# A change to a kernel

A Trainium2 kernel in raw Bass. Each change is traced through the code before it is run; then its result is given, and at the end why.

## The inputs

From the reference program:

~~~python
D_MODEL = 1024
BATCH = 1
SEQ = 512
DEPTH = 2
HEAD_DIM = 64
D_MIX = D_MODEL
D_FF = 2816
PLE_DIM = 256
ROPE_THETA = 10000.0
LN_EPS = 1e-5
RMS_EPS = 1e-6
NEG_INF = -1e30
LOG_FLOOR = 1e-30
ATTN_QBLK = 128
NSA_WIDTH = D_MIX // 4
NSA_HEADS = NSA_WIDTH // HEAD_DIM
NSA_KV = 1
CMP_LEN = 32
CMP_STRIDE = 16
CMP_HID = 256
SEL_BLOCK = 64
SEL_TOPN = 16
SEL_FORCE = 1e4
NSA_WINDOW = 512
NSA_QBLK = SEL_BLOCK
SWA_WIDTH = D_MIX // 4
SWA_HEADS = SWA_WIDTH // HEAD_DIM
SWA_KV = 2
SWA_WINDOW = 128
HGRN_WIDTH = D_MIX // 2
HGRN_HEADS = 4
HGRN_DIM = HGRN_WIDTH // HGRN_HEADS
HGRN_CHUNK = 64
N_IN = (NSA_WIDTH + 6 * NSA_KV * HEAD_DIM + 3 * NSA_HEADS
        + SWA_WIDTH + 2 * SWA_KV * HEAD_DIM + 4 * HGRN_WIDTH)
kernel_name = 'hybrid_nsa_swa_hgrn2_macaron_deepnorm'
_drawn_inputs = setup_inputs
def setup_inputs(seed: int = 0) -> dict:
    key = jax.random.key(seed)
    ks = jax.random.split(key, 20)
    f32 = jnp.float32
    beta = (8.0 * DEPTH) ** -0.25
    def nrm(k, shape, scale):
        return jax.random.normal(k, shape, f32) * scale
    return {
        'x': nrm(ks[0], (BATCH, SEQ, D_MODEL), 1.0),
        'p': nrm(ks[1], (DEPTH, BATCH, SEQ, PLE_DIM), 1.0),
        'ln_g': 1.0 + nrm(ks[2], (DEPTH, 3, D_MODEL), 0.02),
        'ln_b': nrm(ks[3], (DEPTH, 3, D_MODEL), 0.02),
        'ffn_w_gu': nrm(ks[4], (DEPTH, 2, D_MODEL, 2 * D_FF), D_MODEL ** -0.5),
        'ffn_w_down': nrm(ks[5], (DEPTH, 2, D_FF, D_MODEL), beta * D_FF ** -0.5),
        'w_in': nrm(ks[6], (DEPTH, D_MODEL, N_IN), D_MODEL ** -0.5),
        'w_out': nrm(ks[7], (DEPTH, D_MIX, D_MODEL), beta * D_MIX ** -0.5),
        'cmp_pos': nrm(ks[8], (DEPTH, CMP_LEN, HEAD_DIM), 0.1),
        'cmp_k_w1': nrm(ks[9], (DEPTH, CMP_LEN * HEAD_DIM, CMP_HID), (CMP_LEN * HEAD_DIM) ** -0.5),
        'cmp_k_w2': nrm(ks[10], (DEPTH, CMP_HID, HEAD_DIM), CMP_HID ** -0.5),
        'cmp_v_w1': nrm(ks[11], (DEPTH, CMP_LEN * HEAD_DIM, CMP_HID), (CMP_LEN * HEAD_DIM) ** -0.5),
        'cmp_v_w2': nrm(ks[12], (DEPTH, CMP_HID, HEAD_DIM), CMP_HID ** -0.5),
        'swa_sinks': nrm(ks[13], (DEPTH, SWA_HEADS), 0.5),
        'hgrn_lb_raw': nrm(ks[14], (DEPTH, HGRN_WIDTH), 0.1),
        'hgrn_norm_g': 1.0 + nrm(ks[15], (DEPTH, HGRN_WIDTH), 0.02),
        'ple_w': nrm(ks[16], (DEPTH, PLE_DIM, D_MODEL), beta * PLE_DIM ** -0.5),
        'ple_gate_w': nrm(ks[17], (DEPTH, D_MODEL, D_MODEL), D_MODEL ** -0.5),
        'ple_gate_b': nrm(ks[18], (DEPTH, D_MODEL), 0.02),
    }
def setup_inputs(seed=0):
    import zlib
    import numpy as np
    out = dict(_drawn_inputs(seed))
    spreads = {}
    factors = {'cmp_pos': 7.947,
     'cmp_k_w1': 4.628,
     'cmp_k_w2': 4.836,
     'swa_sinks': 8.0,
     'hgrn_lb_raw': 4.548,
     'hgrn_norm_g': 8.0,
     'ple_gate_b': 8.0}
    for name, (base, spread) in spreads.items():
        noise = np.random.default_rng([zlib.crc32(name.encode()), seed]).standard_normal(out[name].shape)
        drawn = base * np.exp(spread * noise) if base else spread * noise
        out[name] = __import__('jax').numpy.asarray(drawn.astype(out[name].dtype))
    for name, factor in factors.items():
        out[name] = (out[name] * factor).astype(out[name].dtype)
    return out
~~~

## The kernel

This version passes the check below. Parts that the changes do not touch are left out, as marked.

~~~python
from contextlib import ExitStack
import numpy as np
import concourse.bass as bass
from concourse import mybir
F32 = mybir.dt.float32
F32R = mybir.dt.float32r
ALU = mybir.AluOpType
ACT = mybir.ActivationFunctionType
AX = mybir.AxisListType
P = 128
D_MODEL, SEQ, DEPTH, D_FF, PLE_DIM = 1024, 512, 2, 2816, 256
HEAD_DIM, NSA_HEADS, SWA_HEADS, HGRN_HEADS = 64, 4, 4, 4
CMP_LEN, CMP_STRIDE, CMP_HID = 32, 16, 256
N_CMP = (SEQ - CMP_LEN) // CMP_STRIDE + 1
DT = D_MODEL // P
FT = D_FF // P
QT = SEQ // P
PT_ = PLE_DIM // P
KT = DT
# ... lines 20 to 25 left out
RAW, SPLIT = 3, 4
SBUF_BEGIN, SBUF_END = 16512, 229344
LEVELS, FINE = 7, 4
T_Q, T_CMP, T_KK, T_VV, T_GATE, T_SQ, T_SK, T_SV, T_HQ, T_HF, T_HI, T_HG = 0, 2, 3, 4, 5, 6, 8, 9, 10, 14, 18, 22
# ... lines 30 to 61 left out
def build(nc, x, p, ln_g, ln_b, ffn_w_gu, ffn_w_down, w_in, w_out, cmp_pos, cmp_k_w1, cmp_k_w2, cmp_v_w1,
          cmp_v_w2, swa_sinks, hgrn_lb_raw, hgrn_norm_g, ple_w, ple_gate_w, ple_gate_b, consts_d, rope_d, out):
    with ExitStack() as whole:
# ... lines 65 to 70 left out
        ps = whole.enter_context(nc.psum_tensor("banks", [P, 8, 512], F32))
        low = [SBUF_BEGIN]
        ident = place(low, "ident", [P, P])
        mean_w = place(low, "mean_w", [P, P])
        mask_r = place(low, "mask_r", [P, C_HG - C_MASK], F32R)
        ident_r = place(low, "ident_r", [P, P], F32R)
        hgp = place(low, "hgp", [P, DEPTH, 3, HGRN_HEADS])
        gbh = place(low, "gbh", [P, DEPTH * DT])
        sinks = place(low, "sinks", [P, DEPTH * SWA_HEADS])
        high = [SBUF_END - 4 * (3 * DT * SEQ + 2 * SEQ + P)]
        low[0] += (high[0] - low[0]) % (4 * P)
        raw = place(low, "w_raw", [P, RAW, KT, P])
        whi = place(low, "w_hi", [P, SPLIT, KT, P], F32R)
        wlo = place(low, "w_lo", [P, SPLIT, KT, P], F32R)
        STAGE_END = high[0]
        xhi = place(high, "xhi", [P, DT, SEQ], F32R)
        xT = place(high, "xT", [P, DT, SEQ])
        par = place(high, "par", [P, P])
        xsum = place(high, "xsum", [P, SEQ])
        shift = place(high, "shift", [P, SEQ])
        xlo = place(high, "xlo", [P, DT, SEQ], F32R)
        PG, PB, PGB, PNG, PLB = 0, 24 * DEPTH, 48 * DEPTH, 56 * DEPTH, 60 * DEPTH
        SIZE = {"y_raw": (2, 4, 2), "y_ok": (DT - 1, DT, DT - 1), "m0_mm": 1, "squared": (DT - 1, DT, DT - 1), "sq_used": DT - 1, "acc": DT - 2,
                "mean_mm": (2, 1, 2), "sq_mm": (2, 1, 2), "d2_out": (2, 1, 2), "v_out": (2, 1, 2), "r_out": (2, 1, 2),
                "scaled": (0, DT, 0), "affine": (0, DT, 0), "x_hi": (DT, 0, DT, 0), "x_lo": (DT, 0, DT, 0),
# ... lines 96 to 102 stand in the diff
                "ms_out": 4, "rs_act": 4, "o_done": 4, "pos_turned": 1, "pos_out": 1, "blk_zero": 1, "blk_done": 2,
                "rope_swap": 24, "rope_step": 6, "rope_out": 6, "swapped": 4,
                "sv_turned": 1, "sv_out": 1, "gate_turned": 1, "gates_in": 1, "hg_gated": 4, "hg_hi": 4, "hg_lo": 4,
                "cmp_mm": 8, "hid_act": 1, "hid_dve": 1, "hid_turned": 1, "hid_out": 1, "vc_zero": 1, "kc_mm": 1, "kc_out": 6,
                "sc_ready": 1, "sc_sub": 1, "sc_exp": 1, "pc_done": 1, "pct_ready": 1, "pct_out": 1,
                "half_done": DT, "s_ready": 24, "nb_ready": 24, "exp_done": 24, "p_norm": 24, "pt_ready": 24,
# ... lines 109 to 115 stand in the diff
            size = SIZE[name]
            if isinstance(size, int):
                return sems[name], size * i + n
            return sems[name], (i // len(size)) * sum(size) + sum(size[:i % len(size)]) + n
        steps = {"dve": 0, "act": 0}
        def then(eng, which, ins):
            ins.then_inc(sems[f"{which}_step"], 1)
            steps[which] += 1
            eng.wait_ge(sems[f"{which}_step"], steps[which])
        def piece_of(w, layer, k0, kt, c0, n=P):
            return w[layer].rearrange("(t p) n -> p t n", p=P)[:, k0:k0 + kt, c0:c0 + n]
        stream, split_at, first_of, cmp_at = [], [], {}, {}
        def add(src, kt, n=P, split=True, cmp=None):
# ... lines 129 to 133 left out
        for layer in range(DEPTH):
            for half in range(2):
                first_of["ffn", layer, half] = len(split_at)
# ... lines 137 to 170 left out
        def load_piece(sp, c):
            src, kt, n, _n, of_cmp = stream[c]
            if c >= RAW:
                _s, _k, _w, before, cmp = stream[c - RAW]
                if cmp is None:
                    sp.wait_ge(sems["lo_done"], before + 1)
# ... lines 177 to 188 left out
        def load_until(sp, state, c):
            while state[0] < min(c, len(stream)):
                load_piece(sp, state[0])
                state[0] += 1
        def split_hi(act, n):
            if n >= TOTAL:
                return
            c = split_at[n]
            act.wait_ge(raw_in[c % RAW], arrived(c))
            if n >= SPLIT:
                act.wait_ge(sems["mm_done"], n - SPLIT + 1)
            act.activation(part_view(whi, n), raw_view(c).rearrange("p k n -> p (k n)"), ACT.Copy).then_inc(sems["hi_done"], 1)
        def split_lo(dve, n):
            if n >= TOTAL:
                return
            dve.wait_ge(sems["hi_done"], n + 1)
            dve.tensor_tensor(part_view(wlo, n), raw_view(split_at[n]).rearrange("p k n -> p (k n)"), part_view(whi, n),
                              ALU.subtract).then_inc(sems["lo_done"], 1)
        def ahead(s):
            return (4, 5) if s == 3 else (6, 7) if s == 4 else (s + 3,)
        def three(pe, bank, w_hi, w_lo, x_hi, x_lo, first, last):
            pe.matmul(bank, w_hi, x_hi, start=first, stop=False)
            pe.matmul(bank, w_hi, x_lo, start=False, stop=False)
            return pe.matmul(bank, w_lo, x_hi, start=False, stop=last)
        def multiply(pe, n, bank, hi, lo, first=True, last=True, ks=None, ready=None, finish=True):
            kt = stream[split_at[n]][1]
            ks = range(kt) if ks is None else ks
            pe.wait_ge(sems["lo_done"], n + 1)
            slot = n % SPLIT
# ... lines 218 to 222 left out
            if finish:
                mm.then_inc(sems["mm_done"], 1)
        def multiply_first(pe, n, banks, version):
            for u in range(3):
                pe.wait_ge(sems["lo_done"], n + u + 1)
            for k in range(DT + 1):
                if k < DT:
                    pe.wait_ge(*upto("x_hi", version, k + 1))
                    for u in range(3):
                        slot = (n + u) % SPLIT
                        pe.matmul(ps[:, banks[u], :], whi[:, slot, k, :], xhi[:, k, :], start=(k == 0), stop=False)
                        pe.matmul(ps[:, banks[u], :], wlo[:, slot, k, :], xhi[:, k, :], start=False, stop=False)
                if k:
                    pe.wait_ge(*upto("x_lo", version, k))
                    for u in range(3):
                        slot = (n + u) % SPLIT
                        mm = pe.matmul(ps[:, banks[u], :], whi[:, slot, k - 1, :], xlo[:, k - 1, :], start=False, stop=(k == DT))
                        if k == DT:
                            mm.then_inc(sems["mm_done"], 1)
        HALVES = (slice(0, SEQ // 2), slice(SEQ // 2, SEQ))
        def multiply_halves(pe, n, banks, f, behind):
            for h, cols in enumerate(HALVES):
                x_hi, x_lo = ("x_hi_a", "x_hi_b")[h], ("x_lo_a", "x_lo_b")[h]
                for k in range(DT + 1):
                    if k < DT:
                        pe.wait_ge(*upto(x_hi, f, k + 1))
                        for u in range(3):
                            if h == 0 and k == 0:
                                pe.wait_ge(sems["lo_done"], n + u + 1)
                            slot, to = (n + u) % SPLIT, ps[:, banks[u], cols]
                            pe.matmul(to, whi[:, slot, k, :], xhi[:, k, cols], start=(k == 0), stop=False)
                            pe.matmul(to, wlo[:, slot, k, :], xhi[:, k, cols], start=False, stop=False)
                    if k:
                        pe.wait_ge(*upto(x_lo, f, k))
                        for u in range(3):
                            slot = (n + u) % SPLIT
                            mm = pe.matmul(ps[:, banks[u], cols], whi[:, slot, k - 1, :], xlo[:, k - 1, cols], start=False, stop=(k == DT))
                            if h == 1 and k == DT:
                                mm.then_inc(sems["mm_done"], 1)
# ... lines 262 to 279 left out
        def norm_act(act, i, version, between):
# ... lines 281 to 285 left out
            act.activation(shift[:], shift[:], ACT.Exp, scale=-0.5).then_inc(sems["r_out"], 1)
            for j in range(DT):
# ... lines 288 to 290 left out
                act.activation(xhi[:, j, :], xT[:, j, :], ACT.Identity, bias=b, scale=g).then_inc(sems["x_hi"], 1)
                act.activation(xT[:, j, :], xT[:, j, :], ACT.Identity, bias=b, scale=g).then_inc(sems["affine"], 1)
                if j == 4:
                    between()
        def x_low(dve, i, version, j):
            dve.wait_ge(*upto("affine", i, j + 1))
            dve.wait_ge(*upto("x_hi", version, j + 1))
            dve.tensor_tensor(xlo[:, j, :], xT[:, j, :], xhi[:, j, :], ALU.subtract).then_inc(sems["x_lo"], 1)
        def norm_dve(dve, i, version, eps, between=None):
# ... lines 300 to 309 left out
            dve.scalar_tensor_tensor(out=t, in0=ps[:, 7, :], scalar=eps, in1=r, op0=ALU.add, op1=ALU.subtract).then_inc(sems["v_out"], 1)
# ... lines 311 to 315 left out
            for j in range(DT):
                if j > 1:
                    dve.wait_ge(sems["dve_step"], centred[j])
                dve.tensor_tensor(xT[:, j, :], xT[:, j, :], t, ALU.mult).then_inc(sems["scaled"], 1)
# ... lines 320 to 326 left out
        def stats_act(act, i, h):
            cols, bank = HALVES[h], (6, 7)[h]
            act.wait_ge(*upto("mean_mm", i, h + 1))
            act.activation(shift[:, cols], ps[:, bank, cols], ACT.Square).then_inc(sems["d2_out"], 1)
        def root_act(act, i, h):
            cols = HALVES[h]
            act.wait_ge(*upto("v_out", i, h + 1))
            then(act, "act", act.activation(shift[:, cols], xsum[:, cols], ACT.Ln))
            act.activation(shift[:, cols], shift[:, cols], ACT.Exp, scale=-0.5).then_inc(sems["r_out"], 1)
        def tile_act(act, f, i, h, j):
            layer, which, cols = i // 3, i % 3, HALVES[h]
            scaled, x_hi, affine = (("scaled_a", "x_hi_a", "affine_a"), ("scaled_b", "x_hi_b", "affine_b"))[h]
# ... lines 339 to 341 left out
            act.activation(xhi[:, j, cols], xT[:, j, cols], ACT.Identity, bias=b, scale=g).then_inc(sems[x_hi], 1)
            act.activation(xT[:, j, cols], xT[:, j, cols], ACT.Identity, bias=b, scale=g).then_inc(sems[affine], 1)
        def variance_dve(dve, i, h, bank):
            cols = HALVES[h]
# ... lines 346 to 348 left out
            dve.scalar_tensor_tensor(out=xsum[:, cols], in0=ps[:, bank, cols], scalar=4.0 * LN_EPS, in1=shift[:, cols],
                                     op0=ALU.add, op1=ALU.subtract).then_inc(sems["v_out"], 1)
# ... lines 351 to 356 left out
        def centre_dve(dve, h, j):
            cols = HALVES[h]
            dve.tensor_tensor(xT[:, j, cols], xT[:, j, cols], ps[:, (6, 7)[h], cols], ALU.subtract).then_inc(sems["dve_step"], 1)
            steps["dve"] += 1
            return steps["dve"]
        def scale_dve(dve, h, j, centred):
            cols = HALVES[h]
            dve.wait_ge(sems["dve_step"], centred)
            dve.tensor_tensor(xT[:, j, cols], xT[:, j, cols], xsum[:, cols], ALU.mult).then_inc(sems[("scaled_a", "scaled_b")[h]], 1)
        def low_dve(dve, f, h, j):
            cols = HALVES[h]
            affine, x_hi, x_lo = (("affine_a", "x_hi_a", "x_lo_a"), ("affine_b", "x_hi_b", "x_lo_b"))[h]
            dve.wait_ge(*upto(affine, f, j + 1))
            dve.wait_ge(*upto(x_hi, f, j + 1))
            dve.tensor_tensor(xlo[:, j, cols], xT[:, j, cols], xhi[:, j, cols], ALU.subtract).then_inc(sems[x_lo], 1)
        at_f = [low[0]]
        hhi = place(at_f, "hhi", [P, FT, SEQ], F32R)
        hlo = place(at_f, "hlo", [P, FT, SEQ], F32R)
        gate = place(at_f, "gate", [P, 2, SEQ])
        prod = place(at_f, "prod", [P, 2, SEQ])
        sqsum = place(at_f, "sqsum", [P, SEQ])
        phi = place(at_f, "phi", [P, PT_, SEQ], F32R)
        plo = place(at_f, "plo", [P, PT_, SEQ], F32R)
        assert at_f[0] <= STAGE_END
        sq_f = [prod[:, 0, :], prod[:, 1, :]]
        pin = gate[:, :, :].rearrange("p a (b n) -> p (a b) n", n=PLE_DIM)
        UP = 2 * FT
        def ffn_of(layer, half):
# ... lines 385 to 391 stand in the diff
                slot = (last + part) % SPLIT
                for k in ks:
                    mm = three(pe, ps[:, bank, cols], whi[:, slot, k, :], wlo[:, slot, k, :], hhi[:, k0 + k, cols], hlo[:, k0 + k, cols],
                               k0 + k == 0, k0 + k == FT - 1)
                return mm
            for s in range(3, UP):
                q, u = s // 2, s % 2
                if q >= 2:
                    pe.wait_ge(*upto("h_done", f, q - 1))
                multiply(pe, n0 + s, 2 * (q % 2) + u, lambda k: xhi[:, k, :], lambda k: xlo[:, k, :])
            for j in range(DT - 1):
                for part, (k0, kt) in enumerate(DOWN):
# ... lines 404 to 413 left out
                    if (j, part) == (3, 0) and half:
                        pe.wait_ge(*upto("p_in", layer, 16 * QT))
                        for k in range(PT_):
                            for t in range(QT):
                                mm = pe.transpose(ps[:, 2 + k, t * P:(t + 1) * P], pin[:, t, k * P:(k + 1) * P], ident[:])
                            mm.then_inc(sems["p_turned"], 1)
            (a_, b_), sq, sq_b = HALVES, sq_f[(DT - 1) % 2], 2 if half else 3
            pe.wait_ge(*upto("y_ok", i, DT - 2))
            for part in range(3):
                pe.wait_ge(sems["lo_done"], last + part + 1)
# ... lines 424 to 434 left out
            pe.matmul(ps[:, 6, a_], mean_w[:], xT[:, DT - 1, a_], start=False, stop=True).then_inc(sems["mean_mm"], 1)
            pe.wait_ge(*upto("sq_half", f, 1))
            pe.matmul(ps[:, 7, a_], mean_w[:], sq[:, a_], start=False, stop=True).then_inc(sems["sq_mm"], 1)
            last_tile(0, 4, b_, range(3, DT)).then_inc(sems["mm_done"], 1)
            last_tile(1, 4, b_, range(DT)).then_inc(sems["mm_done"], 1)
            pe.wait_ge(*upto("v_out", i, 1))
            pe.matmul(ps[:, 7, b_], mean_w[:], xsum[:, b_], start=True, stop=False)
            last_tile(2, 4, b_, range(DOWN[2][1])).then_inc(sems["mm_done"], 1)
# ... lines 443 to 446 left out
        def second_mean(pe, f, i):
            pe.wait_ge(*upto("y_half", f, 2))
            pe.matmul(ps[:, 7, HALVES[1]], mean_w[:], xT[:, DT - 1, HALVES[1]], start=False, stop=True).then_inc(sems["mean_mm"], 1)
        def second_squares(pe, f, i, bank):
            pe.wait_ge(*upto("sq_half", f, 2))
            pe.matmul(ps[:, bank, HALVES[1]], mean_w[:], sq_f[(DT - 1) % 2][:, HALVES[1]], start=False, stop=True).then_inc(sems["sq_mm"], 1)
        def ffn_act(act, layer, half):
            f, i, version, n0 = ffn_of(layer, half)
            def silu(q):
                act.wait_ge(sems["mm_done"], n0 + 2 * q + 1)
                if q >= 2:
                    act.wait_ge(*upto("h_done", f, q - 1))
                act.activation(gate[:, q % 2, :], ps[:, 2 * (q % 2), :], ACT.Silu).then_inc(sems["gate_done"], 1)
            def hidden_hi(q):
                act.wait_ge(*upto("h_done", f, q + 1))
                act.activation(hhi[:, q, :], prod[:, q % 2, :], ACT.Copy).then_inc(sems["h_hi"], 1)
            for s in range(3, UP + 3 * DT):
# ... lines 464 to 473 left out
                if s >= UP:
# ... lines 475 to 483 left out
                    if half and (j, part) == (4, 0):
                        for k in range(PT_):
                            act.wait_ge(*upto("p_turned", layer, k + 1))
                            act.activation(phi[:, k, :], ps[:, 2 + k, :], ACT.Copy).then_inc(sems["p_hi"], 1)
            following = n0 + UP + 3 * DT
            def square(h):
# ... lines 490 to 492 left out
                act.activation(sq_f[(DT - 1) % 2][:, HALVES[h]], xT[:, DT - 1, HALVES[h]], ACT.Square).then_inc(sems["sq_half"], 1)
# ... lines 494 to 514 left out
        def ffn_dve(dve, layer, half):
            f, i, version, n0 = ffn_of(layer, half)
            def product(q):
                dve.wait_ge(*upto("gate_done", f, q + 1))
                dve.wait_ge(sems["mm_done"], n0 + 2 * q + 2)
# ... lines 520 to 526 left out
                dve.wait_ge(sems["mm_done"], n0 + UP + 3 * j + 3)
# ... lines 528 to 558 left out
                        dve.tensor_tensor(plo[:, k, :], ps[:, 2 + k, :], phi[:, k, :], ALU.subtract).then_inc(sems["p_lo"], 1)
            following, j = n0 + UP + 3 * DT, DT - 1
            def evict_half(h):
                if h == 0:
                    dve.wait_ge(*upto("half_mm", f, 1))
                else:
                    dve.wait_ge(sems["mm_done"], following)
                cols = HALVES[h]
                dve.tensor_tensor(xT[:, j, cols], xT[:, j, cols], ps[:, (5, 4)[h], cols], ALU.add).then_inc(sems["y_half"], 1)
# ... lines 568 to 613 left out
        def ffn_pool(pool, layer, half):
            i = ffn_of(layer, half)[1]
            for j in range(1, DT - 1):
# ... lines 617 to 619 left out
                pool.tensor_tensor(xsum[:], xT[:, 0, :] if j == 1 else xsum[:], xT[:, j, :], ALU.add).then_inc(sems["acc"], 1)
# ... lines 621 to 624 left out
        def ffn_sp(sp, state, layer, half):
            n0 = ffn_of(layer, half)[3]
            if half:
                load_until(sp, state, split_at[n0 + UP + 7])
                sp.wait_ge(*upto("h_done", 2 * layer + 1, FT))
                for t in range(QT):
                    sp.dma_start(pin[:, t, :], p[layer, 0, t * P:(t + 1) * P, :]).then_inc(sems["p_in"], 16)
            load_until(sp, state, split_at[n0 + UP + 3 * DT - 1] + 1)
        E_BANK, G_BANK, TURN_BANK = (0, 1, 2, 6, 7, 0, 3, 4), (3, 4, 5, 3, 4, 5, 6, 7), (0, 1, 2, 5)
        def embed_pe(pe, layer, at_, tiles):
            n, whole_ = first_of["ple", layer] + at_, PLE_ORDER[at_]
            pe.wait_ge(sems["lo_done"], n + 1)
            if at_ == 0:
                pe.wait_ge(*upto("p_lo", layer, PT_))
            hi, lo = (part_view(t, n).rearrange("p (k n) -> p k n", k=PT_) for t in (whi, wlo))
            for j in tiles:
                if j == 5:
                    pe.wait_ge(*upto("e_done", layer, 1))
                if j >= 6:
                    pe.wait_ge(*upto("e_act", layer, j - 2))
# ... lines 645 to 648 left out
            if tiles[-1] == whole_[-1]:
                mm.then_inc(sems["mm_done"], 1)
        def turn_out(pe, layer, tiles):
            for j in tiles:
                pe.wait_ge(*upto("e_done", layer, max(j + 1, 6)))
                if j >= 4:
                    pe.wait_ge(*upto("emptied", 1, j - 3))
                for t in range(QT):
                    mm = pe.transpose(ps[:, TURN_BANK[j % 4], t * P:(t + 1) * P], xT[:, j, t * P:(t + 1) * P], ident[:])
                mm.then_inc(sems["turned"], 1)
        def ple_pe(pe, layer):
            n0 = first_of["ple", layer]
            def gates_of(at_, j, need):
                pe.wait_ge(*upto("e_act" if j < 6 else "e_done", layer, need))
                multiply(pe, n0 + at_, G_BANK[j], lambda k: xhi[:, k, :], lambda k: xlo[:, k, :])
            def behind(h, k):
                if (h, k) == (0, 1):
                    embed_pe(pe, layer, 0, (1,))
                if (h, k) == (0, DT):
                    pe.wait_ge(*upto("v_out", 3 * layer + 2, 2))
                    embed_pe(pe, layer, 0, (2,))
            multiply_halves(pe, n0 + 1, (3, 4, 5), 2 * layer + 1, behind)
            embed_pe(pe, layer, 4, (3, 4, 5))
            gates_of(5, 3, 1)
            gates_of(6, 4, 2)
# ... lines 674 to 684 stand in the diff
            def sigm(j):
                act.wait_ge(sems["mm_done"], n0 + piece[j] + 1)
                if j >= 2:
                    act.wait_ge(*upto("e_done", layer, j - 1))
                act.activation(gate[:, j % 2, :], ps[:, G_BANK[j], :], ACT.Tanh, scale=0.5,
                               bias=gbh[:, DT * layer + j:DT * layer + j + 1]).then_inc(sems["e_act"], 1)
            def x_high(j):
                act.wait_ge(sems["mm_done"], n0 + 11)
                act.wait_ge(*upto("e_done", layer, max(j + 1, 6)))
                act.activation(xhi[:, j, :], xT[:, j, :], ACT.Copy).then_inc(sems["x_hi"], 1)
            for j in range(3):
                sigm(j)
                split_hi(act, n0 + 5 + j)
            split_hi(act, n0 + 8)
            for j in range(3, 6):
                sigm(j)
                split_hi(act, n0 + 6 + j)
            split_hi(act, n0 + 12)
            sigm(6)
            split_hi(act, n0 + 13)
            if layer < DEPTH - 1:
                for j in range(3):
                    x_high(j)
                sigm(7)
                for j in range(3, DT):
# ... lines 710 to 720 stand in the diff
                dve.wait_ge(*upto("e_act", layer, j + 1))
                then(dve, "dve", dve.scalar_tensor_tensor(out=prod[:, j % 2, :], in0=gate[:, j % 2, :], scalar=1.0,
                                                          in1=ps[:, E_BANK[j], :], op0=ALU.add, op1=ALU.mult))
                dve.scalar_tensor_tensor(out=xT[:, j, :], in0=prod[:, j % 2, :], scalar=0.5, in1=xT[:, j, :],
                                         op0=ALU.mult, op1=ALU.add).then_inc(sems["e_done"], 1)
            def x_lower(j):
                dve.wait_ge(*upto("x_hi", 4 * layer + 4, j + 1))
                dve.tensor_tensor(xlo[:, j, :], xT[:, j, :], xhi[:, j, :], ALU.subtract).then_inc(sems["x_lo"], 1)
            for j in range(3):
                combine(j)
                split_lo(dve, n0 + 5 + j)
            split_lo(dve, n0 + 8)
            for j in range(3, 6):
                combine(j)
                split_lo(dve, n0 + 6 + j)
            split_lo(dve, n0 + 12)
            combine(6)
            split_lo(dve, n0 + 13)
            if layer < DEPTH - 1:
                for j in range(3):
                    x_lower(j)
                combine(7)
                for j in range(3, DT):
# ... lines 744 to 750 stand in the diff
        proj = place(at_m, "proj", [P, 22, SEQ])
        lev = place(at_m, "lev", [P, 2 * LEVELS, SEQ])
        hmask = place(at_m, "hmask", [P, (FINE + 2) * P])
        reset = place(at_m, "reset", [P, SEQ])
        lsp = place(at_m, "lsp", [P, SEQ])
        lsg = place(at_m, "lsg", [P, SEQ])
        karg = place(at_m, "karg", [P, SEQ])
        logf = place(at_m, "logf", [P, SEQ])
        cum = place(at_m, "cum", [P, SEQ])
        qkd = place(at_m, "qkd", [P, 4, SEQ])
# ... lines 761 to 763 left out
        state = place(at_m, "state", [P, 2, P])
# ... lines 765 to 794 left out
        T_SK_SWAP, T_KK_SWAP = T_HQ + 2, T_HF + 2
# ... lines 796 to 798 left out
        def projected(eng, layer, tile):
            eng.wait_ge(*chunk_out(layer, ORDER.index(tile)))
# ... lines 801 to 825 left out
        def tokens(c):
            return slice(c * P, (c + 1) * P)
# ... lines 828 to 841 left out
        def in_pe(pe, layer):
            i, version, n0 = mix_of(layer)
# ... lines 844 to 945 left out
        def in_act(act, layer):
            i, version, n0 = mix_of(layer)
            def out(s):
                act.wait_ge(sems["mm_done"], n0 + s + 1)
# ... lines 950 to 1047 left out
        def in_dve(dve, layer):
            i, version, n0 = mix_of(layer)
            def out(s):
                dve.wait_ge(sems["mm_done"], n0 + s + 1)
# ... lines 1052 to 1214 left out
        def mix_sp(sp, state, layer):
            i, version, n0 = mix_of(layer)
# ... lines 1217 to 1231 left out
        SWA, SLC, WIN = range(3)
# ... lines 1233 to 1261 left out
        def scores(pe, layer, n):
# ... lines 1263 to 1272 left out
            for hh in range(2):
                qs = proj[half(hh), T_SQ + g if kind == SWA else (T_HQ + 1, T_HF + 1)[g], tokens(i)]
                if kind == SWA:
                    ks = T_SK if g == hh else T_SK_SWAP
                else:
                    ks = T_KK if kind - SLC == hh else T_KK_SWAP
# ... lines 1279 to 1304 left out
        def heads_pe(pe, layer):
            i_norm, version, n0 = mix_of(layer)
# ... lines 1307 to 1428 left out
        def heads_act(act, layer):
            i_norm, version, n0 = mix_of(layer)
# ... lines 1431 to 1434 left out
            def between(n):
                for g in HG_HI.get(n, ()):
                    act.wait_ge(sems["mm_done"], w0)
# ... lines 1438 to 1444 left out
                if n == HID_TURN:
                    act.wait_ge(*upto("hid_turned", layer, 1))
                    turned = ps[:, 7, 0:P].rearrange("p (m b n) -> p m b n", m=2, b=2)
                    act.activation(hid[:], turned[:, :, 0, :], ACT.Copy)
                    act.activation(hid_v, turned[:, :, 1:2, :].broadcast_to([P, 2, 4, 32]), ACT.Copy).then_inc(sems["hid_out"], 1)
                if n == KC_TURN:
# ... lines 1451 to 1455 left out
                    for q4 in range(4):
                        rows_ = slice(32 * q4, 32 * q4 + 32)
# ... lines 1458 to 1466 left out
            for n in range(UNITS + 4):
# ... lines 1468 to 1478 left out
                if n < UNITS:
# ... lines 1480 to 1483 left out
                    for hh in range(2):
                        e = act.activation(prob[n % 3][:, hh, 0:w_], ps[:, score_bank(n) + hh, 0:w_], ACT.Exp, scale=SCALE,
                                           bias=nb[:, n % 2, hh:hh + 1], accum_out=sums[:, n % 2, hh:hh + 1])
# ... lines 1487 to 1499 left out
        def heads_dve(dve, layer):
            i_norm, version, n0 = mix_of(layer)
            w0 = n0 + N_IN
            def between(n):
# ... lines 1504 to 1507 left out
                if n == HID_DVE:
                    dve.wait_ge(*upto("hid_act", layer, 1))
                    dve.scalar_tensor_tensor(out=hid_t, in0=hid_t, scalar=1.0, in1=ps[0:64, 5, 0:CMP_HID],
                                             op0=ALU.add, op1=ALU.mult).then_inc(sems["hid_dve"], 1)
                if n == SC_TURN:
# ... lines 1513 to 1515 left out
                    dve.tensor_tensor(p_cmp, sc, st_cmp[:, 0, :, None].broadcast_to([P, UN, NC]), ALU.subtract).then_inc(sems["sc_sub"], 1)
                if n == SC_TURN + 1:
# ... lines 1518 to 1524 left out
                    dve.tensor_tensor(p_cmp, p_cmp, st_cmp[:, 2, :, None].broadcast_to([P, UN, NC]), ALU.mult).then_inc(sems["pc_done"], 1)
            def half_out(c):
                dve.wait_ge(sems["mm_done"], w0 + c + 1)
                dve.scalar_tensor_tensor(out=xT[:, c, :], in0=xT[:, c, :], scalar=ALPHA, in1=ps[:, 7, :],
                                         op0=ALU.mult, op1=ALU.add).then_inc(sems["half_done"], 1)
# ... lines 1530 to 1543 left out
            def out_lo(g):
                dve.wait_ge(*upto("o_hi", layer, g + 1))
                j = GROUP_TILE[g]
                dve.tensor_tensor(xlo[:, j, :], ps[:, 6, :], xhi[:, j, :], ALU.subtract).then_inc(sems["o_lo"], 1)
            for n in range(UNITS + 4):
                if 0 < n < UNITS:
                    row_max(dve, layer, n)
                for g in HG_LO.get(n, ()):
                    dve.wait_ge(*upto("hg_hi", layer, g + 1))
                    dve.tensor_tensor(xlo[:, 4 + g, :], proj[:, T_HI + g, :], xhi[:, 4 + g, :], ALU.subtract).then_inc(sems["hg_lo"], 1)
# ... lines 1554 to 1562 left out
            def add(a, bank, sem):
                dve.wait_ge(sems["mm_done"], w0 + DT + a + 1)
                dve.tensor_tensor(xT[:, a, :], xT[:, a, :], ps[:, bank, :], ALU.add).then_inc(sems[sem], 1)
            def less(a, sem):
                return dve.tensor_tensor(xT[:, a, :], xT[:, a, :], shift[:], ALU.subtract).then_inc(sems[sem], 1)
# ... lines 1568 to 1571 left out
            for a in range(4):
                add(a, ATT_BANK[a], "y_raw")
                split_lo(dve, w0 + DT + 4 + a)
# ... lines 1575 to 1580 left out
            for a in range(4, DT):
                dve.wait_ge(sems["dve_step"], ready)
                add(a, ATT_BANK[a], "y_ok")
                if a < DT - 1:
                    ready = pre(a + 1)
                    split_lo(dve, w0 + 2 * DT + a - 4)
            norm_dve(dve, i_norm, version + 1, LN_EPS, lambda: split_lo(dve, w0 + 2 * DT + 3))
        def heads_pool(pool, layer):
            i = mix_of(layer)[0]
            for j in range(1, DT - 1):
                pool.wait_ge(*upto("y_ok", i, j + 1))
                if j > 1:
                    pool.wait_ge(*upto("acc", i, j - 1))
                pool.tensor_tensor(xsum[:], xT[:, 0, :] if j == 1 else xsum[:], xT[:, j, :], ALU.add).then_inc(sems["acc"], 1)
        at_s = [low[0]]
        xin = place(at_s, "xin", [P, QT, D_MODEL])
        rows = place(at_s, "rows", [P, P])
# ... lines 1598 to 1610 stand in the diff
                               (hgrn_norm_g.rearrange("l (j q) -> (l j) q", q=P), PNG, 4 * DEPTH),
                               (hgrn_lb_raw.rearrange("l (j q) -> (l j) q", q=P), PLB, 4 * DEPTH)):
                sp.dma_start(rows[r0:r0 + n, :], src).then_inc(sems["rows_in"], 16)
# ... lines 1614 to 1641 stand in the diff
            act.wait_ge(sems["lbt"], 4)
            act.activation(lbs[:, 5, :], lbs[:, 5, :], ACT.Ln).then_inc(sems["lba"], 1)
            act.wait_ge(sems["masks_in"], 16)
            act.activation(mask_r[:], masks[:], ACT.Copy)
# ... lines 1646 to 1660 stand in the diff
            r0, r1 = par[:, PLB:PLB + 4], par[:, PLB + 4:PLB + 8]
            dve.tensor_scalar(gbh[:], par[:, PGB:PGB + DT * DEPTH], 0.5, None, ALU.mult)
            dve.tensor_tensor(lbs[:, 0, :], r0, r1, ALU.max).then_inc(sems["lbt"], 1)
            dve.wait_ge(sems["lbt"], 2)
            dve.tensor_tensor(lbs[:, 1, :], r0, lbs[:, 0, :], ALU.subtract)
            dve.tensor_tensor(lbs[:, 2, :], r1, lbs[:, 0, :], ALU.subtract).then_inc(sems["lbt"], 1)
            dve.wait_ge(sems["lba"], 1)
            dve.tensor_tensor(lbs[:, 5, :], lbs[:, 3, :], lbs[:, 4, :], ALU.add).then_inc(sems["lbt"], 1)
            dve.wait_ge(sems["lba"], 2)
            dve.tensor_tensor(hgp[:, 1, 1, :], lbs[:, 1, :], lbs[:, 5, :], ALU.subtract).then_inc(sems["lbt"], 1)
            dve.tensor_tensor(hgp[:, 1, 0, :], lbs[:, 2, :], lbs[:, 5, :], ALU.subtract).then_inc(sems["lbt"], 1)
            dve.wait_ge(sems["lbt"], 6)
            dve.tensor_scalar(hgp[:, 1, 0, :], hgp[:, 1, 0, :], LN_FLOOR, None, ALU.max)
            dve.memset(hgp[:, 0, 0, :], LN_FLOOR).then_inc(sems["lbt"], 1)
            dve.wait_ge(sems["fixed"], 1)
            dve.wait_ge(sems["lbt"], 7)
# ... lines 1677 to 1691 stand in the diff
                state = [0]
                start_sp(sp, state)
                for layer in range(DEPTH):
                    ffn_sp(sp, state, layer, 0)
                    mix_sp(sp, state, layer)
                    ffn_sp(sp, state, layer, 1)
                    ple_sp(sp, state, layer)
                end_sp(sp)
            @block.gpsimd
            def _(pool):
                start_pool(pool)
                for layer in range(DEPTH):
# ... lines 1704 to 1708 left out
            def _(pe):
                start_pe(pe)
                for layer in range(DEPTH):
# ... lines 1712 to 1717 left out
            def _(act):
# ... lines 1719 to 1726 left out
            def _(dve):
# ... lines 1728 to 1750 left out
~~~

## The check

Each version is built for the chip and then run in the instruction-level simulator with its race detector on. The run must end, and the outputs must be finite and agree with the reference within bounds. A version can fail by a data race, a semaphore race, a deadlock, NaN or inf, wrong values, a read of memory that it has not written, or a refusal by the build. The simulator fills memory that was never written with NaN and refuses most reads of bytes that still belong to an earlier tile.

## Change 1, to the kernel above

~~~diff
--- before.py
+++ after.py
@@ -96,7 +96,7 @@
                 "half_mm": 1, "y_half": 2, "sq_half": 2, "scaled_a": DT, "affine_a": DT, "x_hi_a": DT, "x_lo_a": DT,
                 "scaled_b": DT, "affine_b": DT, "x_hi_b": DT, "x_lo_b": DT,
                 "gate_done": FT, "h_done": FT, "h_hi": FT, "h_lo": FT,
-                "p_in": 16 * QT, "p_turned": PT_, "p_hi": PT_, "p_lo": PT_, "e_act": DT, "e_done": DT,
+                "p_in": 16 * QT, "p_turned": PT_, "p_hi": PT_, "p_lo": PT_, "e_act": (DT, DT + 1), "e_done": (DT, DT + 1),
                 "misc_in": 16 * 3, "aux_in": 16 * 3, "rope_in": 16 * 2, "made": 4, "out_act": 15, "out_dve": 11,
                 "a0": 4, "d0": 4, "a1": 4, "d1": 4, "d2": 4, "p2": 4, "lev_exp": 8, "a2": 4, "d3": 4, "c_mm": 16, "att_done": 16,
                 "b4_mm": 17, "b4_out": 17, "st_mm": 12, "st_out": 12, "pv_done": 16, "o_raw": 4, "sq_done": 4, "ms_mm": 4,
@@ -109,7 +109,7 @@
                 "ev_act": 24, "v_done": 24, "o_hi": 4, "o_lo": 4, "turned": DT, "emptied": DT}
         sems = {name: nc.alloc_semaphore(name) for name in SIZE}
         for name in ("hi_done", "lo_done", "mm_done", "dve_step", "act_step", "ident_in", "x_in0", "x_in1", "rows_in", "masks_in", "sinks_in",
-                     "par_in", "lbt", "lba", "fixed", "stored"):
+                     "mean_in", "gate_half", "last_turned", "last_out", "par_in", "lbt", "lba", "fixed", "stored"):
             sems[name] = nc.alloc_semaphore(name)
         raw_in = [nc.alloc_semaphore(f"raw_in{k}") for k in range(RAW)]
         def upto(name, i, n):
@@ -385,7 +385,10 @@
             return 2 * layer + half, 3 * layer + 2 * half, 4 * layer + 2 * half, first_of["ffn", layer, half]
         def ffn_pe(pe, layer, half):
             f, i, version, n0 = ffn_of(layer, half)
-            multiply_first(pe, n0, (0, 1, 2), version)
+            if f:
+                multiply_first(pe, n0, (0, 1, 2), version)
+            else:
+                pe.wait_ge(*upto("emptied", 0, DT))
             last = n0 + UP + 3 * (DT - 1)
             def last_tile(part, bank, cols, ks):
                 k0 = DOWN[part][0]
@@ -674,11 +677,33 @@
             gates_of(7, 5, 3)
             embed_pe(pe, layer, 8, (6, 7))
             gates_of(9, 6, 4)
-            if layer == DEPTH - 1:
+            if layer < DEPTH - 1:
+                gates_of(10, 7, 5)
+            else:
                 turn_out(pe, layer, (0, 1, 2, 3))
-            gates_of(10, 7, 5)
-            if layer == DEPTH - 1:
-                turn_out(pe, layer, (4, 5, 6, 7))
+                last_gate(pe, layer)
+                turn_out(pe, layer, (4, 5, 6))
+                turn_last(pe, layer, 1)
+        LAST_BANK, LAST_TURN = (7, 6), (5, 7)
+        def last_gate(pe, layer):
+            n = first_of["ple", layer] + 10
+            slot = n % SPLIT
+            pe.wait_ge(sems["lo_done"], n + 1)
+            for h, cols in enumerate(HALVES):
+                pe.wait_ge(*(upto("e_act", layer, 7) if h else upto("e_done", layer, 5)))
+                for k in range(DT):
+                    mm = three(pe, ps[:, LAST_BANK[h], cols], whi[:, slot, k, :], wlo[:, slot, k, :], xhi[:, k, cols], xlo[:, k, cols],
+                               k == 0, k == DT - 1)
+                    if (h, k) == (1, 4):
+                        turn_last(pe, layer, 0)
+                mm.then_inc(sems["mm_done" if h else "gate_half"], 1)
+        def turn_last(pe, layer, h):
+            pe.wait_ge(*upto("e_done", layer, DT + h))
+            if h == 0:
+                pe.wait_ge(*upto("emptied", 1, 4))
+            for t in (2 * h, 2 * h + 1):
+                mm = pe.transpose(ps[:, LAST_TURN[h], tokens(t)], xT[:, DT - 1, tokens(t)], ident[:])
+            mm.then_inc(sems["last_turned"], 1)
         def ple_act(act, layer):
             n0 = first_of["ple", layer]
             piece = (1, 2, 3, 5, 6, 7, 9, 10)
@@ -710,11 +735,20 @@
                     x_high(j)
                 split_hi(act, n0 + 14)
             else:
-                for j in range(3):
+                for j in range(4):
                     out_tile(act, j)
-                sigm(7)
-                for j in range(3, DT):
+                for h, cols in enumerate(HALVES):
+                    if h:
+                        act.wait_ge(sems["mm_done"], n0 + 11)
+                    else:
+                        act.wait_ge(sems["gate_half"], 1)
+                        act.wait_ge(*upto("e_done", layer, 6))
+                    act.activation(gate[:, 1, cols], ps[:, LAST_BANK[h], cols], ACT.Tanh, scale=0.5,
+                                   bias=gbh[:, DT * layer + 7:DT * layer + 8]).then_inc(sems["e_act"], 1)
+                for j in range(4, DT - 1):
                     out_tile(act, j)
+                act.wait_ge(sems["last_out"], 2)
+                act.dma_start(last_rows(1), xo[:, 2:4, tokens(DT - 1)]).then_inc(sems["stored"], 16)
         def ple_dve(dve, layer):
             n0 = first_of["ple", layer]
             def combine(j):
@@ -744,7 +778,15 @@
                     x_lower(j)
                 split_lo(dve, n0 + 14)
             else:
-                combine(7)
+                for h, cols in enumerate(HALVES):
+                    dve.wait_ge(*upto("e_act", layer, DT + h))
+                    then(dve, "dve", dve.scalar_tensor_tensor(out=prod[:, 1, cols], in0=gate[:, 1, cols], scalar=1.0,
+                                                              in1=ps[:, E_BANK[7], cols], op0=ALU.add, op1=ALU.mult))
+                    dve.scalar_tensor_tensor(out=xT[:, 7, cols], in0=prod[:, 1, cols], scalar=0.5, in1=xT[:, 7, cols],
+                                             op0=ALU.mult, op1=ALU.add).then_inc(sems["e_done"], 1)
+                    dve.wait_ge(sems["last_turned"], h + 1)
+                    dve.tensor_copy(xo[:, 2 * h:2 * h + 2, tokens(DT - 1)],
+                                    ps[:, LAST_TURN[h], cols].rearrange("p (t n) -> p t n", n=P)).then_inc(sems["last_out"], 1)
         def ple_sp(sp, state, layer):
             load_until(sp, state, split_at[first_of["ple", layer] + 10] + 1)
         at_m = [low[0]]
@@ -1598,13 +1640,14 @@
         lbs = place(at_s, "lbs", [P, 6, HGRN_HEADS])
         masks = place(at_s, "masks", [P, C_HG - C_MASK])
         xo = xin
+        def load_x(eng, f, ts):
+            for t in ts:
+                eng.dma_start(xin[:, t, f * SEQ:(f + 1) * SEQ], x[0, t * P:(t + 1) * P, f * SEQ:(f + 1) * SEQ]).then_inc(sems[f"x_in{f}"], 16)
         def start_sp(sp, state):
             sp.dma_start(ident[:], consts_d[:, C_ID:C_ID + P]).then_inc(sems["ident_in"], 16)
-            for f in range(2):
-                for t in range(QT):
-                    sp.dma_start(xin[:, t, f * SEQ:(f + 1) * SEQ], x[0, t * P:(t + 1) * P, f * SEQ:(f + 1) * SEQ]).then_inc(sems[f"x_in{f}"], 16)
-                load_until(sp, state, f + 1)
+            load_x(sp, 0, (0, 1))
             load_until(sp, state, 3)
+            load_x(sp, 1, range(QT))
             for src, r0, n in ((ln_g.rearrange("l t (j q) -> (l t j) q", q=P), PG, 24 * DEPTH),
                                (ln_b.rearrange("l t (j q) -> (l t j) q", q=P), PB, 24 * DEPTH),
                                (ple_gate_b.rearrange("l (j q) -> (l j) q", q=P), PGB, 8 * DEPTH),
@@ -1614,28 +1657,69 @@
             sp.dma_start(masks[:], consts_d[:, C_MASK:C_HG]).then_inc(sems["masks_in"], 16)
             sp.dma_start(sinks[:], swa_sinks.rearrange("l h -> (l h)").partition_broadcast(P)).then_inc(sems["sinks_in"], 16)
         def start_pool(pool):
-            pool.memset(mean_w[:], 1.0 / D_MODEL)
+            pool.memset(mean_w[:], 1.0 / D_MODEL).then_inc(sems["mean_in"], 1)
             pool.memset(hgp[:, 0, 1, :], 0.0).then_inc(sems["fixed"], 1)
-        def start_pe(pe):
-            pe.wait_ge(sems["ident_in"], 16)
-            for j in range(DT):
-                if j % 4 == 0:
-                    pe.wait_ge(sems[f"x_in{j // 4}"], 16 * QT)
+        X_BANK = (3, 4, 5, 6, 7, 3, 4, 5)
+        def warm(pe, n):
+            for _ in range(n):
+                pe.matmul(ps[:, 7, 0:P], mean_w[:], mean_w[:], start=True, stop=True)
+        def turn_in(pe, tiles):
+            for j in tiles:
                 if j >= 5:
                     pe.wait_ge(*upto("emptied", 0, j - 4))
                 for t in range(QT):
-                    mm = pe.transpose(ps[:, 3 + j % 5, tokens(t)], xin[:, t, tokens(j)], ident[:])
+                    mm = pe.transpose(ps[:, X_BANK[j], tokens(t)], xin[:, t, tokens(j)], ident[:])
                 mm.then_inc(sems["turned"], 1)
+        def first_products(pe, u, ks):
+            pe.wait_ge(sems["lo_done"], u + 1)
+            for k in ks:
+                pe.wait_ge(*upto("x_hi", 0, k + 1))
+                pe.wait_ge(*upto("x_lo", 0, k + 1))
+                mm = three(pe, ps[:, u, :], whi[:, u, k, :], wlo[:, u, k, :], xhi[:, k, :], xlo[:, k, :], k == 0, k == DT - 1)
+            if k == DT - 1:
+                mm.then_inc(sems["mm_done"], 1)
+        def start_pe(pe):
+            pe.wait_ge(sems["mean_in"], 1)
+            warm(pe, 14)
+            pe.wait_ge(sems["ident_in"], 16)
+            pe.wait_ge(sems["x_in0"], 16 * QT)
+            turn_in(pe, range(4))
+            warm(pe, 4)
+            first_products(pe, 0, range(4))
+            first_products(pe, 1, range(4))
+            pe.wait_ge(sems["x_in1"], 16 * QT)
+            turn_in(pe, range(4, DT))
+            first_products(pe, 2, range(4))
             pe.wait_ge(*upto("emptied", 0, 4))
             pe.wait_ge(sems["rows_in"], 16 * 5)
             pe.transpose(ps[:, 6, 0:P], rows[:], ident[:]).then_inc(sems["par_in"], 1)
+            for u in range(3):
+                first_products(pe, u, range(4, DT))
         def start_act(act):
+            load_x(act, 0, (2, 3))
             act.preload_act_table_set("natural_log_exp_and_others")
-            for j in range(DT):
-                act.wait_ge(*upto("emptied", 0, j + 1))
-                act.activation(xhi[:, j, :], xT[:, j, :], ACT.Copy).then_inc(sems["x_hi"], 1)
-                if j in (1, 2, 3, 5):
-                    split_hi(act, (1, 2, 3, 5).index(j))
+            def high(j):
+                act.wait_ge(*upto("turned", 0, j + 1))
+                act.activation(xhi[:, j, :], ps[:, X_BANK[j], :], ACT.Copy).then_inc(sems["x_hi"], 1)
+            def whole_tile(j):
+                act.wait_ge(*upto("x_lo", 0, j + 1))
+                act.activation(xT[:, j, :], ps[:, X_BANK[j], :], ACT.Copy).then_inc(sems["emptied"], 1)
+            high(0)
+            split_hi(act, 0)
+            high(1)
+            high(2)
+            high(3)
+            split_hi(act, 1)
+            whole_tile(0)
+            whole_tile(1)
+            split_hi(act, 2)
+            whole_tile(2)
+            whole_tile(3)
+            for j in range(4, DT):
+                high(j)
+            split_hi(act, 3)
+            for j in range(4, DT):
+                whole_tile(j)
             act.wait_ge(sems["lbt"], 3)
             act.activation(lbs[:, 3, :], lbs[:, 1, :], ACT.Exp)
             act.activation(lbs[:, 4, :], lbs[:, 2, :], ACT.Exp).then_inc(sems["lba"], 1)
@@ -1646,15 +1730,19 @@
             act.activation(ident_r[:], ident[:], ACT.Copy)
             act.preload_act_table_set("silu_and_others")
         def start_dve(dve):
-            for j in range(DT + 1):
-                if j < DT:
-                    dve.wait_ge(*upto("turned", 0, j + 1))
-                    dve.tensor_copy(xT[:, j, :], ps[:, 3 + j % 5, :]).then_inc(sems["emptied"], 1)
-                if j:
-                    dve.wait_ge(*upto("x_hi", 0, j))
-                    dve.tensor_tensor(xlo[:, j - 1, :], xT[:, j - 1, :], xhi[:, j - 1, :], ALU.subtract).then_inc(sems["x_lo"], 1)
-                if j in (2, 3, 4, 6):
-                    split_lo(dve, (2, 3, 4, 6).index(j))
+            def low_part(j):
+                dve.wait_ge(*upto("x_hi", 0, j + 1))
+                dve.tensor_tensor(xlo[:, j, :], ps[:, X_BANK[j], :], xhi[:, j, :], ALU.subtract).then_inc(sems["x_lo"], 1)
+            low_part(0)
+            split_lo(dve, 0)
+            low_part(1)
+            low_part(2)
+            low_part(3)
+            split_lo(dve, 1)
+            split_lo(dve, 2)
+            for j in range(4, DT):
+                low_part(j)
+            split_lo(dve, 3)
             dve.wait_ge(sems["par_in"], 1)
             dve.tensor_copy(par[:], ps[:, 6, 0:P]).then_inc(sems["lbt"], 1)
             dve.wait_ge(sems["lbt"], 1)
@@ -1677,15 +1765,23 @@
             for l in range(DEPTH):
                 d = dve.tensor_tensor(hgp[:, l, 2, :], hgp[:, l, 1, :], hgp[:, l, 0, :], ALU.subtract)
             d.then_inc(sems["lbt"], 1)
+            dve.wait_ge(*upto("emptied", 0, DT))
+        def last_rows(h):
+            return out[0, 2 * h * P:2 * (h + 1) * P, (DT - 1) * P:DT * P].rearrange("(t p) n -> p t n", p=P)
         def out_tile(act, j):
             act.wait_ge(*upto("turned", 1, j + 1))
             act.activation(xo[:, :, tokens(j)], ps[:, TURN_BANK[j % 4], :].rearrange("p (t n) -> p t n", n=P), ACT.Copy).then_inc(sems["emptied"], 1)
         def end_sp(sp):
-            for f in range(2):
-                sp.wait_ge(*upto("emptied", 1, 4 * f + 4))
-                for t in range(QT):
-                    sp.dma_start(out[0, t * P:(t + 1) * P, f * SEQ:(f + 1) * SEQ], xo[:, t, f * SEQ:(f + 1) * SEQ]).then_inc(sems["stored"], 16)
-            sp.wait_ge(sems["stored"], 16 * 2 * QT)
+            sp.wait_ge(*upto("emptied", 1, 4))
+            for t in range(QT):
+                sp.dma_start(out[0, t * P:(t + 1) * P, 0:SEQ], xo[:, t, 0:SEQ]).then_inc(sems["stored"], 16)
+            sp.wait_ge(sems["last_out"], 1)
+            sp.dma_start(last_rows(0), xo[:, 0:2, tokens(DT - 1)]).then_inc(sems["stored"], 16)
+            sp.wait_ge(*upto("emptied", 1, DT - 1))
+            for h in range(2):
+                rows_ = out[0, 2 * h * P:2 * (h + 1) * P, SEQ:(DT - 1) * P].rearrange("(t p) n -> p t n", p=P)
+                sp.dma_start(rows_, xo[:, 2 * h:2 * h + 2, SEQ:(DT - 1) * P]).then_inc(sems["stored"], 16)
+            sp.wait_ge(sems["stored"], 16 * (QT + 4))
         with nc.Block() as block:
             @block.sync
             def _(sp):
~~~

### Trace

1. Hunks in order.
 - SIZE: `e_act` and `e_done` become `(DT, DT + 1)`, so layer 1 has 9 counts.
 - New semaphores: `mean_in, gate_half, last_turned, last_out`.
 - `ffn_pe`: for f=0, `multiply_first` is replaced by a wait on `emptied` 8.
 - `ple_pe`: layer 1 uses `last_gate` (banks 7, 6 by halves), `turn_out` of 4..6, and `turn_last` (banks 5, 7).
 - `ple_act` and `ple_dve`: tile 7 goes by halves; DVE copies it into `xo`; Act issues one store.
 - Start: x loads are split between SP and Act; PE warms on bank 7 and makes the first products in banks 0–2; Act writes `xhi` and `xT` from PSUM; DVE writes `xlo` from PSUM.
 - End: stores are regrouped.

2. `upto` for the tuples. Layer 0 has base 0 and limit 8; layer 1 has base 8. `e_done` layer 1 ends at 8+9=17: tiles 0–6 give 15, the halves 16 and 17. `turn_last` h=0 waits `DT+0` = 8 → 16, h=1 → 17. These match. `e_act` likewise: the halves are 8 and 9, and DVE waits `DT + h`. No further layer follows.

3. PE start. `mean_w` is written by the pool memset, which increments `mean_in`; PE waits for it. Fourteen warm matmuls write bank 7, columns 0:128, fp32, start and stop. Nobody reads them. Tile 4 goes to `X_BANK[4]`=7, which PE transposes in later; writes by one PE queue land in order, as the Trainium skill's PSUM page says. The four warm matmuls after `turn_in(range(4))` also precede tile 4's transposes. Closed.

4. x loads. SP issues t=0,1 and Act t=2,3 on `x_in0`, four transfers giving 64. PE waits for all 64, so no partial count is used. `x_in1` has four loads from SP, also 64. `load_until(sp, state, 3)` issues pieces 0..2 with c < RAW, so no `lo_done` wait is needed. Closed.

5. Tiles by bank: 0→3, 1→4, 2→5, 3→6, 4→7, 5→3, 6→4, 7→5. `turn_in` for j≥5 waits `emptied` j−4, so tile 5 needs tile 0 emptied. `whole_tile(j)` waits `x_lo` j+1, and `low_part(j)` waits `x_hi` j+1. The bank is read by Act (`high`), then DVE, then Act, in a semaphore chain. Does `whole_tile(0)` on Act run while DVE reads another bank? That is a different bank, so no conflict. Does `high(1)` on bank 4 overlap DVE's read of bank 3? Different banks again. Is DVE reading bank 3 (tile 0) while PE transposes tile 3 into bank 6? Also different. Each PE write that reuses a tile's bank is gated by `emptied`, which follows `x_lo`, which follows `x_hi`. Closed.

6. Deadlock at start.
 - Act: high0, split0 (raw piece 0), high1–3, split_hi1, whole0, whole1, split_hi2, whole2, whole3, high4–7, split_hi3, whole4–7.
 - DVE: low0, split_lo0, low1–3, split_lo1, split_lo2, low4–7, split_lo3.
 - PE: turn 0–3, products u0 k0–3 (lo_done 1, x_lo 4), u1 (lo_done 2), turn 4–7, u2.
 
 Act's `whole0` needs x_lo 1; `whole3` needs x_lo 4, which DVE does before split_lo1. split_lo2 needs hi_done 3, which Act issues after whole1. `high(5)` needs `turned` 6, which needs emptied 1; `high(7)` needs emptied 3, all before high4. No cycle. PE reaches `turn_in(4..)` after u1's lo_done 2, which DVE gives without needing tiles 4–7. Closed.

7. Does split 3 need something? `split_hi(act, 3)` has n=3 < SPLIT, so it has no `mm_done` wait. Piece c=3 reuses raw slot 0; its load waits `lo_done` before+1 and is issued by SP after `start_sp`, or at `load_until` in `ffn_sp`. SP is not blocked: `start_sp` has no wait on Act. `split_lo(3)` follows in DVE order. Closed.

8. PE parameter transpose. `pe.wait_ge(emptied 4)` covers bank 6 (tile 3, `X_BANK[3]`=6). `rows_in` is 80. Bank 6 columns 0:P are then read by DVE after `par_in`. DVE reaches `par_in` after low 4–7 and split_lo3. PE reaches the transpose after `first_products(2, range(4))`, which needs lo_done 3, given before low4. Fine. Is `mean` needed in bank 6 later? DVE's read of `par` must precede later PE writes to bank 6, which lie far into the FFN; the reader is the same `lbt` chain as before the change, and the parameters come from it.

9. `first_products` accumulation. Groups for u=0,1,2 are in banks 0,1,2, each started at k=0 and continued at k=4 after transposes into other banks. `first_mm` clears only its own bank, per the Trainium skill's PSUM page, and other banks are not affected. `if k == DT - 1` uses the last k, 3 or 7, so `mm_done` is incremented once per u. The total is 3, the same as `multiply_first`. `stop=True` comes only on the last.
 Operand dtypes: F32R `whi` and `xhi` as before. `xhi[:, j, :]` is written from PSUM by Act Copy with F32R output, as `hhi` is. The subtraction `xlo = PSUM − xhi` has a single PSUM input. Legal.

10. Does `x_hi` or `x_lo` counting change? SIZE `x_hi` version 0 has 8, `x_lo` 8. Still eight each. `turned` 0 has 8 and `emptied` 0 has 8. Only Act increments `emptied` in the start phase now. In layer 1's end, `emptied` reaches 7 only (`range(4)` + `range(4, 7)`), and `turned` 7 as well. End waits: `emptied` 1,4 and `DT-1`=7. Matches.

11. `xT` visibility. FFN half 0 adds into `xT` on DVE, scaling and so on; DVE ends `start_dve` with `emptied` 8, and PE also waits `emptied` 8 in `ffn_pe`. Act wrote `xT` itself. Pool reads `xT` only after `y_ok`. PE's wait for f=0 also orders Act's and DVE's reads of banks 3,4,5,7 before PE's FFN writes: s=3 goes to bank 2·(1%2)+1 = 3, and tile 5 in bank 3 is emptied. Good. Does `xin` (stage overlay) overlap `hhi`? `hhi` is written by Act, and `hlo`, `gate` and `prod` by others, in the same low region. Act's `gate` write is gated by `mm_done`; PE's reads of `xin` precede `mm_done` 1 of u=0, since the u=0 final product follows all of `turn_in`. The `rows` read by PE also comes before it. `masks` and `lbs` are read or written by Act and DVE in `start_act`/`start_dve`: DVE's `prod` writes follow DVE's own start, and DVE waits `gate_done`, which follows Act's start in issue order. This relation between Act's `masks`/`lbs` accesses and DVE's later writes was present before; nothing in it is altered. DVE's added final wait is `emptied` 8, an Act increment placed before the `lbs` activations.

12. WAR on raw and `whi` slots in FFN: `split_hi(n=4)` needs mm_done 1, met by u=0. `load_piece` is unchanged.

13. `ple_pe`, layer 1. Order: `gates_of(9,6,4)`, `turn_out(0..3)`, `last_gate`. `G_BANK[7]` was 7 and `E_BANK[7]`=4, `E_BANK[6]`=3, `G_BANK[6]`=6, `TURN_BANK`=(0,1,2,5).
 `turn_out(j)` waits `e_done` max(j+1,6): tiles 0–5 combined, so E banks 0,1,2,6,7,0 and G banks 3,4,5 are free. Bank 5 for j=3: `G_BANK[5]`=5 was read by sigm(5), before e_done 6. Fine.
 `last_gate` h=0 writes bank 7, columns 0:256; it waits e_done 5 (E of tile 4 in bank 7), and it is past 6 anyway. h=1 writes bank 6, columns 256:512; it waits `e_act` 7, so sigm(6) has read `G_BANK[6]`=6. `E_BANK[3]`=6 was consumed earlier. Good.

14. Within h=1 at k=4, `turn_last(pe, layer, 0)` writes bank 5, columns 0:256, amid an open group in bank 6. Different banks. Its wait: `e_done` 16, i.e. DVE half 0, needs `e_act` 16 by Act half 0, which needs `gate_half` 1, incremented after h=0 completes. Also `emptied` 1,4: tile 3 out of bank 5, done by Act `out_tile(3)` before the gates. Act order: `out_tile(0..3)` needs turned 1..4, issued before `last_gate`. OK. Act also waits e_done 6 before writing `gate[:,1]`: tile 5 used slot 1; met. No cycle: DVE's half 0 waits `last_turned` 1, which PE gives in the middle of h=1; DVE half 1 then waits `e_act` 9, from Act after `mm_done` n0+11.

15. Correctness of `mm_done` n0+11: `last_gate` h=1's final matmul is the eleventh piece, n0+10. Each `embed_pe` and gate increments once, as before. `mm` after `turn_last` at k=4 is reassigned at k=5..7, so the increment sits on k=7's matmul; `turn_last` has its own local `mm`. Good.

16. Act h=1 reads bank 6, columns 256:512, after `mm_done`. Meanwhile PE goes to `turn_out(4,5,6)` on banks 0,1,2: j=4 waits e_done 6, `emptied` 1; j=6 waits e_done 7, `emptied` 3. Fine. `turn_last(1)` writes bank 7, columns 256:512, after e_done 17. Bank 7's half-0 gate was read by Act before `e_act` 16, before e_done 16. Closed.
 DVE reads `E_BANK[7]`=4 cols for halves; its PE write (embed 8) completed, ordering: `combine(7)` previously had waits in omitted lines, including perhaps `mm_done` for embed. Now `e_act` half 0 follows gate_half, a later PE matmul. PE matmuls complete in order. Closed for hardware; `gate_half` is a PE increment on a later PE instruction, which covers embed 8.
 DVE half 0's WAR on `prod[:,1]`: the tile 5 combine on DVE waited `then`, and its read by the second instruction is before e_done 14 (6 in layer). DVE's own `prod` rewrite has a wait on `e_act` 8+8, which Act gave after e_done 6. Ordered.

17. xT half 0 by DVE while PE's `last_gate` reads `xhi` and `xlo`, not `xT`. PE transposes `xT` half 0 after e_done 16; DVE writes half 1 of different columns. Then DVE copies bank 5, columns 0:256, into `xo[:, 0:2, 896:1024]`; shape [P,2,128] matches. h=1 reads `ps[:,7,256:512]`. Good.
 `xo` aliases `xin` at `low`, over `hhi` and `hlo`; layer 1's FFN has finished by then. Does `xo` overlap `gate`, `prod` or `phi`? `xo` is 16 KiB per partition from `low`, and `hhi` is 22·512·4 = 45,056 bytes. So it lies inside `hhi`, whose PE reads precede `mm_done` values already awaited. DVE's write to `xo` follows `last_turned`, after those reads.

18. Stores. `last_rows(0)` after `last_out` 1 reads `xo[:, 0:2, 896:1024]`; the DRAM side `(t p) n -> p t n` has the same shape. Columns 0:512 (4), tile 7 (2), columns 512:896 (2): total 8 = QT+4, so `16 * 8` = 128. Act's own DMA for `last_rows(1)` waits `last_out` 2; both queues feed `stored`, and only the full total is awaited. SP sees `emptied` 7 for tiles 4–6.
 Could `turned` be mis-awaited? `out_tile(j)` for j=4..6 waits turned 8+5..8+7: matches.

19. `e_done` waits by others on layer 1: `gates_of` for tile 6, `embed_pe` for tile 5, `sigm` for tiles 2 to 6; `x_high` is in layer 0 only. `turn_out` j=6: max(7,6)=7. Fine. The old `sigm(7)` on Act is gone in layer 1; its `e_done` 6 wait is kept by hand.

20. Last residual: the start `lo_done` wait. `first_products(u)` waits u+1 only, and slots 0–2 hold `whi`/`wlo`. `lo_done` increments follow `hi_done` waits, so `whi` is covered. In the FFN, `multiply(s=3)` waits lo_done 4. Good. The `mean_w` use in bank 7 by `warm` is fp32, and `ident` is unaffected.

21. Weighing: no fault was found. The riskiest new access is PE's half transpose into bank 5 amid the open group in bank 6; it is closed by `pe.wait_ge(*upto("emptied", 1, 4))` and `upto("e_done", layer, DT + h)`. The remaining doubt is the stage overlay against left-out lines. The forecast is a pass.

Verdict before the run: it passes the check (chance of passing: 80 in 100).

### Result

The version passed the check. It also gave the right result on a Trainium2 chip.

## Why change 1 passed

A near version failed with a data race:

~~~text
PsumBankConflict: PSUM bank conflict (core 0): Activation READ(banks) and the earlier DVE READ(banks) both use PSUM bank 3, partitions 0-31, and nothing orders them: the earlier instruction is DVE instruction #1 and engine Activation is only synchronized with DVE instructions through #0.
Prior Instruction I-16788 : DVE TensorTensor wait:S[x_hi]>=1 out=[dt.float32r@xlo_64_set:[[4096, 128], [1, 512]]] in=[dt.float32@banks_set+1536:[[4096, 128], [1, 512]], dt.float32r@xhi_59_set:[[4096, 128], [1, 512]]] op=AluOpType.subtract  update:S[x_lo]++1
[cut]
~~~

From that version to this one:

~~~diff
--- before.py
+++ after.py
@@ -388,4 +388,6 @@
             if f:
                 multiply_first(pe, n0, (0, 1, 2), version)
+            else:
+                pe.wait_ge(*upto("emptied", 0, DT))
             last = n0 + UP + 3 * (DT - 1)
             def last_tile(part, bank, cols, ks):
@@ -1666,5 +1668,4 @@
                 if j >= 5:
                     pe.wait_ge(*upto("emptied", 0, j - 4))
-                    pe.wait_ge(*upto("x_lo", 0, j - 4))
                 for t in range(QT):
                     mm = pe.transpose(ps[:, X_BANK[j], tokens(t)], xin[:, t, tokens(j)], ident[:])
@@ -1702,4 +1703,5 @@
                 act.activation(xhi[:, j, :], ps[:, X_BANK[j], :], ACT.Copy).then_inc(sems["x_hi"], 1)
             def whole_tile(j):
+                act.wait_ge(*upto("x_lo", 0, j + 1))
                 act.activation(xT[:, j, :], ps[:, X_BANK[j], :], ACT.Copy).then_inc(sems["emptied"], 1)
             high(0)
~~~

The place most easily broken is the start. Act and DVE now both read each tile in PSUM, three times in all: `high(j)`, `low_part(j)`, then `whole_tile(j)`, all on `X_BANK[j]`. `low_part` waits for `x_hi`, so the first pair is ordered. The second pair is ordered by `act.wait_ge(*upto("x_lo", 0, j + 1))` in `whole_tile`. PE's later `emptied` wait then implies that DVE has finished as well, so the bank can be reused for tiles 5 to 7.

The near version kept the `x_lo` wait on PE instead, ahead of reuse, which does not hold Act back. Its message names DVE's `TensorTensor` with `wait:S[x_hi]>=1`, reading bank 3: this is `low_part(0)`. The Activation read is `whole_tile(0)`: of Act's other reads of bank 3 in the start, `high(0)` comes before `x_hi` 1, and those of tile 5 come after PE's `x_lo` wait. Before `whole_tile(0)` Act had no wait on that DVE instruction.

The deciding rule is in the message, and the Trainium skill's PSUM page agrees: two engines on one bank and quadrant collide, reads against reads included. By that page the near version could return wrong data on a chip; not run. The version shown passed the check and gave the right result on a chip.

The trace in hindsight. Step 5 decided it: it chained `high`, `low_part` and `whole_tile` through `x_hi` and `x_lo`, the order the near version lacked. Step 21 called bank 5 the riskiest access, but the near failure lay in step 5's banks.

False steps, all harmless. Step 9: `xhi` written from PSUM "as `hhi` is" is false; Act copies `hhi` from `prod` in SBUF, and the printed write from PSUM is that of `phi`. Step 11: `gate` written "by others" than Act is false; `silu` on Act writes it, as the step's next sentence implies. Step 13: banks 3, 4 and 6 are not free at `turn_out`; tiles 0 to 5 are done with them, but they then hold the products of tiles 6 and 7 from `embed_pe` and the gate of tile 6, and `turn_out` uses only banks 0, 1, 2 and 5. Step 16: "`combine(7)` previously had waits in omitted lines" is false; `combine` is printed whole and opens with the `e_act` wait. Step 17: "over `hhi` and `hlo`" is false; `xo` takes 16,384 bytes, inside the 45,056 of `hhi`, as the step then says.

Step 11's unchanged `masks`/`lbs` overlay relation rested partly on left-out lines; the pass settles it for the simulator.

To carry over. When Act and DVE both take a tile straight from PSUM, check that each pair of reads of one bank is ordered on the reading engine itself; a wait on PE before reusing the bank does not order the two readers.
